# A change to a kernel

A Trainium2 kernel in Tile for eight cores. Each change is traced through the code before it is run; then its result is given, and at the end why.

## The inputs

From the reference program:

~~~python
D_MODEL = 1024
BATCH = 1
SEQ = 512
DEPTH = 2
GRID_W = 64
CTX_LEN = 256
ROPE_DIM = 64
ROPE_BASE = 10000.0
EPS = 1e-6
HG_HEADS = 4
HG_DIM = 128
HG_W = HG_HEADS * HG_DIM
MLA_HEADS = 4
MLA_NOPE = 128
MLA_ROPE = ROPE_DIM
MLA_V = 128
MLA_Q_RANK = 384
MLA_KV_RANK = 256
DA_HEADS = 4
DA_DIM = ROPE_DIM
DA_V = 2 * DA_DIM
RT_HEADS = 4
RT_K = ROPE_DIM
RT_V = 128
MLP_HIDDEN = 4 * D_MODEL
CHUNK = 64
Q_BLOCK = 128
ADA_STD = 0.5
N_EVEN = (DEPTH + 1) // 2
N_ODD = DEPTH // 2
A_SPLITS = (HG_W, HG_W, HG_W, HG_W, HG_W, MLA_Q_RANK, MLA_KV_RANK, MLA_ROPE)
C_SPLITS = (DA_HEADS * 2 * DA_DIM, DA_HEADS * 2 * DA_DIM, DA_HEADS * DA_V,
            RT_HEADS * RT_K, RT_HEADS * RT_K, RT_HEADS * RT_V, RT_HEADS * RT_V)
A_IN = sum(A_SPLITS)
C_IN = sum(C_SPLITS)
MIX_W = HG_W + MLA_HEADS * MLA_V
kernel_name = "hybrid_hgrn2_mla_diffattn_retnet_dit"
~~~

The reference program's inputs, by name, type and shape, before any split over the cores:

~~~text
x: bfloat16 [1, 512, 1024]
c: bfloat16 [1, 1024]
ctx: bfloat16 [1, 256, 1024]
c_ctx: bfloat16 [1024]
ada_w: bfloat16 [2, 1024, 6144]
ada_b: bfloat16 [2, 6144]
norm_w: bfloat16 [2, 2, 1024]
w_o: bfloat16 [2, 1024, 1024]
mlp_w1: bfloat16 [2, 1024, 4096]
mlp_w2: bfloat16 [2, 4096, 1024]
a_w_in: bfloat16 [1, 1024, 3264]
hg_lb: bfloat16 [1, 2, 512]
hg_norm: bfloat16 [1, 128]
mla_q_norm: bfloat16 [1, 384]
mla_kv_norm: bfloat16 [1, 256]
mla_w_uq: bfloat16 [1, 384, 768]
mla_w_ukv: bfloat16 [1, 256, 1024]
mla_qk_q: bfloat16 [1, 192]
mla_qk_k: bfloat16 [1, 192]
c_w_in: bfloat16 [1, 1024, 3072]
da_lambda: bfloat16 [1, 4, 64]
da_qk_q: bfloat16 [1, 64]
da_qk_k: bfloat16 [1, 64]
da_subln: bfloat16 [1, 128]
rt_decay: bfloat16 [1, 2, 4]
rt_norm: bfloat16 [1, 128]
~~~

## The kernel

This version passes the check below. Parts that the changes do not touch are left out, as marked.

~~~python
import math
import numpy as np
import ml_dtypes
import concourse.bass as bass
from concourse import mybir
BF = mybir.dt.bfloat16
F32 = mybir.dt.float32
F16 = mybir.dt.float16
ACT = mybir.ActivationFunctionType
ALU = mybir.AluOpType
AX = mybir.AxisListType
ALL = ("core_a", "core_b", "hbm")
GROUPS = [list(range(8))]
EPS = 1e-6
NAT = [0, 1, 2, 4, 3, 5]
def input_shard_spec():
    return {
        "norm_w": (None, None, ALL),
        "w_o": (None, None, ALL),
        "mlp_w1": (None, None, ALL),
        "mlp_w2": (None, ALL, None),
    }
def _tables():
    t = np.arange(128)
    lv = [64, 32, 16, 8, 4, 2, 1]
    M = np.zeros((128, 8, 128), np.float32)
    K = np.zeros((128, 8, 128), np.float32)
# ... lines 28 to 36 left out
    TK = (t[:, None] > t[None]).astype(np.float32)
    TK = np.concatenate([TK, np.ones((128, 1), np.float32), np.zeros((128, 7), np.float32)], 1)
# ... lines 39 to 51 left out
    sgn = np.tile(np.repeat([-1.0, 1.0], 16), 2).astype(np.float32)
# ... lines 53 to 68 left out
def kernel(tc, ins, outs):
    nc = tc.nc
    V, S, PE, G, SP = nc.vector, nc.scalar, nc.tensor, nc.gpsimd, nc.sync
# ... lines 72 to 78 left out
    t_idf = nc.inline_tensor(np.eye(128).astype(np.float32), name="idf")
# ... lines 80 to 84 left out
    h_v, d_v = ps_v // 2, ps_v % 2
    from contextlib import ExitStack
    with ExitStack() as es:
# ... lines 88 to 92 left out
        def T(shape, dt, name, tag=None):
            return sb.tile(shape, dt, name=name, tag=tag or name)
        def M(shape, dt, name, tag=None):
            return cur[0].tile(shape, dt, name=name, tag=tag or name)
        def X(shape, dt, tag, bufs=None):
            return cur[1].tile(shape, dt, name=tag, tag=tag, **({"bufs": bufs} if bufs else {}))
        def W(shape, dt, tag, bufs=None):
            return wk.tile(shape, dt, name=tag, tag=tag, **({"bufs": bufs} if bufs else {}))
        def PA(dt=F32):
            return psa.tile([128, 512 if dt == F32 else 1024], dt, name="pa", tag="pa")
        def PB(dt=F32):
            return psb.tile([128, 1024 if dt == F32 else 2048], dt, name="pb", tag="pb")
# ... lines 105 to 111 left out
        idf = T([128, 128], F32, "idf_s")
# ... lines 113 to 116 left out
        def load_ada(l, s, eng):
            pp = ps_sp if eng is SP else ps_act
            eng.dma_start(out=ada[l][s], in_=ins["ada_w"][l].rearrange("(k p) n -> p k n", p=128)[:, :, bass.ds(pp * 128 + s * 1024, 128)])
        xr = [T([128, 2, 1024], BF, f"xr{p}", f"R4{p}") for p in range(3)]
        xin = ins["x"][0].rearrange("(a b p) f -> b p a f", b=2, p=128)
        S.dma_start(out=rows[0:8, :], in_=ins["c"][0].rearrange("(k p) -> k p", p=128))
        S.dma_start(out=rows[8:16, :], in_=ins["c_ctx"][:].rearrange("(k p) -> k p", p=128))
        S.dma_start(out=idb[:], in_=t_idb[:])
        S.dma_start(out=rows[16:20, :], in_=ins["norm_w"][:].rearrange("a b f -> (a b) f"))
        load_ada(0, 1, SP)
        load_ada(0, 0, SP)
        SP.dma_start(out=rows[20:32, :], in_=ins["ada_b"][:].rearrange("l (s f) -> (l s) f", f=1024)[:, bass.ds(ps_sp * 128, 128)])
        SP.dma_start(out=xr[0][:], in_=ins["ctx"][0].rearrange("(c p) f -> p c f", p=128))
        SP.dma_start(out=xr[1][:], in_=xin[0])
        SP.dma_start(out=xr[2][:], in_=xin[1])
# ... lines 132 to 134 left out
        SP.dma_start(out=idf[:], in_=t_idf[:])
        def in_weights(src):
            for dst, off in ((w_lat[:], lat_off), (w_hg[:, :, 0:128], 512 + d_sp * 512 + h_sp * 128),
                             (w_hg[:, :, 128:256], 1536 + h_sp * 128), (w_hg[:, :, 256:384], h_sp * 128), (w_hg[:, :, 384:512], 2048 + h_sp * 128)):
                V.tensor_copy(dst[:, 0, 0:1], src)
                SP.dma_start(out=dst, in_=awin[:, :, bass.ds(off, 128)])
# ... lines 141 to 166 left out
        def load_layer0():
            wos[0], w1s[0] = T([128, 8, 128], BF, "wo0"), T([128, 8, 512], BF, "w1_0")
            for t, name in ((wos, "w_o"), (w1s, "mlp_w1")):
                SP.dma_start(out=t[0][:], in_=ins[name][0].rearrange("(k p) n -> p k n", p=128))
# ... lines 171 to 173 left out
        w_ckv = T([128, 8, 448], BF, "w_ckv", "wa")
        w_cq = T([128, 8, 192], BF, "w_cq", "wc")
        w_cg = T([128, 8, 128], BF, "w_cg", "wb")
# ... lines 177 to 190 left out
        def table_loads(src):
            for t in (gr[:, 0, 0:1], gr[:, 1, 0:1], lamr[:, 0, 0:1], decr[:, 0:1], distt_s[:, 0:1]):
                V.tensor_copy(t, src)
            SP.dma_start(out=gr[:, 0, :], in_=ins["da_qk_q"][0].partition_broadcast(128))
            SP.dma_start(out=gr[:, 1, :], in_=ins["da_qk_k"][0].partition_broadcast(128))
            SP.dma_start(out=distt_s[:], in_=t_dist[bass.ds(d_sp, 1)].rearrange("a p f -> p (a f)"))
            SP.dma_start(out=lamr[:].rearrange("p a b -> p (a b)"), in_=ins["da_lambda"][0].rearrange("a b -> (a b)").partition_broadcast(128))
            SP.dma_start(out=decr[:], in_=ins["rt_decay"][0][:, bass.ds(h_sp, 1)].rearrange("a b -> (a b)").partition_broadcast(128))
# ... lines 199 to 205 left out
        def rstd(o, i, n):
            S.activation(o, i, ACT.Ln, bias=epsc[:], scale=1.0 / n)
            S.activation(o, o, ACT.Exp, scale=-0.5)
        def times_sigmoid(o, x, n):
            e = W([128, n], F32, "silu_e")
            S.activation(e[:], x, ACT.Exp, scale=-1.0)
            S.activation(e[:], e[:], ACT.Ln, bias=1.0)
            S.activation(e[:], e[:], ACT.Exp, scale=-1.0)
            V.tensor_tensor(o, x, e[:], ALU.mult)
        def silu(o, src, n):
            t = W([128, n], F32, "silu_t")
            V.tensor_scalar(t[:], src, -80.0, None, ALU.max)
            times_sigmoid(o, t[:], n)
        group = {}
        def open_group(bufs, n):
            group["cm"] = tc.collective(replica_groups=GROUPS, shared_outs=bufs, sems=n)
            group["cc"] = group["cm"].__enter__()
            group["i"] = 0
            group["open"] = []
        def arrive(dst):
            for e in list(group["open"]):
                if e[0] is dst:
                    e[1].wait_inc(e[2], e[3], acquire=[dst[:]], expected_ns=e[4])
                    group["open"].remove(e)
        def close_group():
            for e in list(group["open"]):
                arrive(e[0])
            group["cm"].__exit__(None, None, None)
        def bcast_all(tile, src, pat, rearr=False):
            cc, dst = group["cc"], tile[:]
            r = cc.sems[group["i"]]
            group["i"] += 1
            kw = {"rearrange": pat} if rearr else {"repeat": pat}
            inc = cc.remote_dma_broadcast_einops(dst, src, remote_sem=r, **kw)
            n = 1
            for d in dst.shape:
                n *= d
            group["open"].append((tile, cc, r, inc, 1500 + n * 2 // 330))
        def ag(dst, src):
            n = len(src.shape) - 1
            ax = " ".join("abcd"[:n])
            bcast_all(dst, src, f"R p {ax} -> S p R {ax}")
        def a2a(dst, src):
            n = len(src.shape) - 2
            ax = " ".join("abcd"[:n])
            bcast_all(dst, src, f"R p S {ax} -> S p R {ax}", rearr=True)
# ... lines 252 to 257 left out
        sub_s = T([128, 1], F32, "sub_s")
        cols2 = T([128, 32], F32, "cols2")
        lam_init = 0.8 - 0.6 * math.exp(-0.3 * 1)
        mod = [T([128, 6, 2], F32, f"mod{l}") for l in range(2)]
        amul = [T([128, 2, 2], F32, f"amul{l}") for l in range(2)]
        def mod_raw(l, ss):
            pm = PA()
            for s in ss:
                for k in range(8):
                    PE.matmul(pm[:, 2 * s:2 * s + 2], lhsT=ada[l][s][:, k, :], rhs=scT[:].rearrange("p (v k) -> p k v", v=2)[:, k, :], start=k == 0, stop=k == 7)
            a, b = ss[0], ss[-1] + 1
            V.tensor_tensor(mod[l][:, a:b, :], pm[:, 2 * a:2 * b].rearrange("p (s v) -> p s v", v=2),
                            cols[:, 20 + 6 * l + a:20 + 6 * l + b].unsqueeze(2).to_broadcast([128, b - a, 2]), ALU.add)
        def mod_derive(l, ss):
            if 5 in ss:
                V.tensor_scalar(g2x[l][:], mod[l][:, 5, :], 16.0, None, ALU.mult)
            for i in range(2):
                if 3 * i + 1 in ss:
                    V.tensor_scalar(amul[l][:, i, :], mod[l][:, 3 * i + 1, :], 1.0, cols[:, 16 + 2 * l + i:17 + 2 * l + i], ALU.add, ALU.mult)
        def modulation(l, ss):
            mod_raw(l, ss)
            mod_derive(l, ss)
        def load_ada1():
            t = T([128, 8, 4, 128], BF, "ada1b", "w2_0")
            ada[1] = [T([128, 8, 128], BF, f"ada1_{i}", f"adas{i}")[:] for i in range(2)] + [t[:, :, i] for i in range(4)]
            for s in range(6):
                load_ada(1, s, SP)
# ... lines 285 to 288 left out
        mods = T([128, 4], F32, "mods")
        V.tensor_copy(mods[:, 0:2], amul[0][:, 0, :])
        V.tensor_copy(mods[:, 2:4], mod[0][:, 0, :])
        ag(modg, mods[:])
        close_group()
        sh16 = T([128, 8, 2], F16, "sh16")
        in_weights(mods[:, 0:1])
        second_loads()
        def lanes(gens, width):
            gens, active = list(gens), []
            while gens or active:
                while gens and len(active) < width:
                    active.append(gens.pop(0))
                for g in list(active):
                    try:
                        next(g)
                    except StopIteration:
                        active.remove(g)
        xo = [T([128, 256], F32, f"xo{p}") for p in range(3)]
        xT = [T([128, 8, 256], BF, f"xT{p}", f"R3{p}") for p in range(3)]
        XH = [T([128, 8, 256], F16, f"XH{p}", f"R1{p}") for p in range(3)]
        rs0 = M([128, 6], F32, "rs0")
        Rb = M([128, 768], F32, "Rb")
        for p in range(3):
# ... lines 313 to 315 left out
            for hf in range(2):
# ... lines 317 to 320 left out
                V.tensor_copy(xT[p][:, 4 * hf:4 * hf + 4, :].rearrange("p a b -> p (a b)"), px[:])
            V.tensor_copy(xo[p][:], xT[p][:, bass.ds(ps_v, 1), :].rearrange("p a b -> p (a b)"))
        rstd(rs0[:], rs0[:], 1024)
        for p in range(3):
            pR = PA()
            for c in range(2):
                PE.matmul(pR[:, c * 128:c * 128 + 128], lhsT=rs0[:, 2 * p + c:2 * p + c + 1].to_broadcast([128, 128]), rhs=idf[:], start=True, stop=True)
            S.copy(Rb[:, p * 256:p * 256 + 256], pR[:, 0:256])
        whl = [W([128, 2, 8, 128], F16, "w2s") for v in range(2)]
        def lat_weights(v):
            for k in range(8):
                S.activation(whl[v][:, 0, k, :], w_lat[:, k, :], ACT.Copy, scale=modg[:, k, v:v + 1])
                V.scalar_tensor_tensor(whl[v][:, 1, k, :], w_lat[:, k, :], modg[:, k, v:v + 1], whl[v][:, 0, k, :], ALU.mult, ALU.subtract)
        def scale_x(p):
            v = 1 if p == 0 else 0
            for k in range(8):
                if k % 4 == 3:
                    S.activation(XH[p][:, k, :], xT[p][:, k, :], ACT.Copy, scale=modg[:, k, v:v + 1])
                else:
                    V.tensor_scalar(XH[p][:, k, :], xT[p][:, k, :], modg[:, k, v:v + 1], None, ALU.mult)
        V.tensor_copy(sh16[:], modg[:, :, 2:4])
# ... lines 342 to 344 left out
        def shift_zv():
            for v in range(2):
                pb = PA()
                for k in range(8):
                    PE.matmul(pb[:, 0:256], lhsT=sh16[:, k, v:v + 1].to_broadcast([128, 128]), rhs=w_hg[:, k, 0:256], start=k == 0, stop=k == 7)
                S.copy(bzv[:, v, :], pb[:, 0:256])
        bcol = M([128, 3, 2], F32, "bcol")
        def shift_col(i, ws):
            pb = PA()
            for k in range(8):
                PE.matmul(pb[:, 0:2], lhsT=ws[:, k, :], rhs=sh16[:, k, :], start=k == 0, stop=k == 7)
            V.tensor_copy(bcol[:, i, :], pb[:, 0:2])
        shift_col(0, w_lat[:])
        pr2 = PA(BF)
        PE.transpose(pr2[:, 0:32], rows2[:], idb[0:32, 0:32])
        V.tensor_copy(cols2[:], pr2[:, 0:32])
        V.tensor_scalar(sub_s[:], cols2[:, 7:8], 1.0 - lam_init, None, ALU.mult)
        latg = M([128, 1], F32, "latg")
        V.tensor_copy(latg[:], cols2[:, bass.ds(lat_gi, 1)])
        blg = M([128, 2], F32, "blg")
        V.tensor_scalar(blg[:], bcol[:, 0, :], latg[:], None, ALU.mult)
        def silu_b(o, src, R, i, v, n):
            t = W([128, n], F32, "silu_t")
            V.tensor_tensor(t[:], src, R, ALU.mult)
            V.tensor_scalar(t[:], t[:], bcol[:, i, v:v + 1], -80.0, ALU.add, ALU.max)
            yield
            times_sigmoid(o, t[:], n)
        def stat_start(xoa, sgt):
            sq = W([128, 256], BF, "nsq", 2)
            S.activation(sq[:], xoa, ACT.Square)
            pq = PA()
            for c in range(2):
                PE.matmul(pq[:, c:c + 1], lhsT=sq[:, c * 128:c * 128 + 128], rhs=ones_c[:], start=True, stop=True)
            ss = W([128, 2], F32, "nss", 3)
            V.tensor_copy(ss[:], pq[:, 0:2])
            ag(sgt, ss[:])
        def stat_end(sgt):
            arrive(sgt)
            tot = W([128, 2], F32, "ntot", 3)
            V.tensor_reduce(tot[:], sgt[:].rearrange("p r c -> p c r"), AX.X, ALU.add)
            rstd(tot[:], tot[:], 1024)
            pR = PA()
            for c in range(2):
                PE.matmul(pR[:, c * 128:c * 128 + 128], lhsT=tot[:, c:c + 1].to_broadcast([128, 128]), rhs=idf[:], start=True, stop=True)
            return pR
        def scale_send(xoa, l, i, p, hdst):
            v = 1 if p == 0 else 0
            hm = W([128, 256], F16, "nhm", 2)
            V.tensor_scalar(hm[:], xoa, amul[l][:, i, v:v + 1], None, ALU.mult)
            ag(hdst, hm[:])
        def norm_send(pR, xoa, l, i, p, hdst):
            v = 1 if p == 0 else 0
            xn = W([128, 256], F32, "nxn", 3)
            V.tensor_tensor(xn[:], pR[:, 0:256], xoa, ALU.mult)
            hm = W([128, 256], F16, "nhm", 2)
            V.tensor_scalar(hm[:], xn[:], amul[l][:, i, v:v + 1], mod[l][:, 3 * i, v:v + 1], ALU.mult, ALU.add)
            ag(hdst, hm[:])
        def rope_tab(dst_c, dst_s, cc, ssn, g, ns):
            V.tensor_tensor(dst_c, cc, g.unsqueeze(1).to_broadcast([128, ns, 64]), ALU.mult)
            gs = g.rearrange("p (a b c) -> p a b c", a=2, b=2)
            for b in range(2):
                for a in range(2):
                    o = a * 32 + b * 16
                    V.tensor_tensor(dst_s[:, :, o:o + 16], ssn[:, :, o:o + 16],
                                    gs[:, a, 1 - b, :].unsqueeze(1).to_broadcast([128, ns, 16]), ALU.mult)
        ropo = T([128, 2, 3, 64], F32, "ropo")
        mk_c = M([128, 6, 64], F32, "mk_c"); mk_s = M([128, 6, 64], F32, "mk_s")
        mq_c = M([128, 3, 64], F32, "mq_c"); mq_s = M([128, 3, 64], F32, "mq_s")
        def rope_tables():
            for p in range(3):
                V.tensor_copy(ropo[:, :, p, :], rope[:, :, bass.ds(d_v + 2 * p, 1), :].rearrange("p a b c -> p a (b c)"))
            rope_tab(mk_c[:], mk_s[:], rope[:, 0], rope[:, 1], gn[:, 1, 128:192], 6)
            rope_tab(mq_c[:], mq_s[:], ropo[:, 0], ropo[:, 1], gn[:, 0, 128:192], 3)
        LH = [T([128, 8, 256], F16, f"LH{p}", f"R4{p}") for p in range(3)]
        LL = [T([128, 8, 256], F16, f"LL{p}", f"R2{p}") for p in range(3)]
        LSQ = [M([128, 8, 2], F32, f"LSQ{p}") for p in range(3)]
        orx = [M([128, 8, 128], F16, f"orx{p}") for p in range(3)]
        open_group([t[:] for t in LH + LL + LSQ + orx], 12)
        qT = M([128, 768], F16, "hqT")
        kT = M([128, 768], F16, "hkT")
# ... lines 425 to 428 left out
        def lat_lane(p):
            v = 1 if p == 0 else 0
            pl = PA()
            for i in range(2):
# ... lines 433 to 436 left out
            yield
            sq = W([128, 256], BF, "nsq", 2)
            S.activation(sq[:], t[:], ACT.Square, bias=bcol[:, 0, v:v + 1])
            lm = X([128, 2, 256], F16, "kk")
            S.activation(lm[:, 0, :], t[:], ACT.Identity, scale=latg[:], bias=blg[:, v:v + 1])
            V.tensor_scalar(t[:], t[:], latg[:], blg[:, v:v + 1], ALU.mult, ALU.add)
            ag(LH[p], lm[:, 0, :])
            yield
            V.tensor_tensor(lm[:, 1, :], t[:], lm[:, 0, :], ALU.subtract)
            ag(LL[p], lm[:, 1, :])
            pq = PA()
            for c in range(2):
                PE.matmul(pq[:, c:c + 1], lhsT=sq[:, c * 128:c * 128 + 128], rhs=ones_c[:], start=True, stop=True)
            lsqm = X([128, 2], F32, "lsqm")
            V.tensor_copy(lsqm[:], pq[:, 0:2])
            ag(LSQ[p], lsqm[:])
        def hgp_lane(p):
            v = 1 if p == 0 else 0
            zt = X([128, 2, 128], F32, "kvs")
            for c in range(2):
# ... lines 457 to 459 left out
                r = rs0[:, 2 * p + c:2 * p + c + 1]
                V.scalar_tensor_tensor(zt[:, c, :], pz[:, 0:128], r, bzv[:, v, 0:128], ALU.mult, ALU.add)
                V.scalar_tensor_tensor(vN[:, 2 * p + c, :], pz[:, 128:256], r, bzv[:, v, 128:256], ALU.mult, ALU.add)
            yield
            z = zt[:]
            sl = slice(2 * p, 2 * p + 2)
            az = W([128, 2, 128], F32, "silu_e")
            S.activation(az[:], z, ACT.Abs)
            S.activation(az[:], az[:], ACT.Exp, scale=-1.0)
            S.activation(az[:], az[:], ACT.Ln, bias=1.0)
            gg = X([128, 2, 128], F32, "kkf")
            V.scalar_tensor_tensor(gg[:], z, 0.0, az[:], ALU.min, ALU.subtract)
            yield
            V.tensor_scalar(gN[:, sl, :], gg[:], -60000.0, None, ALU.max)
            V.tensor_tensor(gg[:], gg[:], z, ALU.subtract)
            S.activation(kN[:, sl, :], gg[:], ACT.Exp)
            yield
            pk = PA(F16)
            for c in range(2):
                PE.transpose(pk[:, c * 128:c * 128 + 128], kN[:, 2 * p + c, :], idh[:])
            S.copy(kT[:, p * 256:p * 256 + 256], pk[:, 0:256])
        def hgq_lane(p):
            v = 1 if p == 0 else 0
            pq = PA()
            for k in range(8):
                PE.matmul(pq[:, 0:256], lhsT=w_hg[:, k, 256:384], rhs=XH[p][:, k, :], start=k == 0, stop=k == 7)
            yield from silu_b(qT[:, p * 256:p * 256 + 256], pq[:, 0:256], Rb[:, p * 256:p * 256 + 256], 1, v, 256)
        def gate_lane(p):
            v = 1 if p == 0 else 0
            pg = PA()
            for k in range(8):
                PE.matmul(pg[:, 0:256], lhsT=w_hg[:, k, 384:512], rhs=XH[p][:, k, :], start=k == 0, stop=k == 7)
            yield from silu_b(gT[:, p, :], pg[:, 0:256], Rb[:, p * 256:p * 256 + 256], 2, v, 256)
        KV = M([128, 6, 128], F32, "KV")
        DEC = M([128, 6], F32, "DEC")
        QH = M([128, 6, 128], F16, "QH")
# ... lines 496 to 533 left out
        SIN = M([128, 6, 128], F16, "SIN")
        state = [None]
        def hg_states(i0, i1):
# ... lines 537 to 539 left out
            A_ = [0, 1, 2, 4, 3, 5]
            B_ = [1, 0, 5, 3, 4, 2]
# ... lines 542 to 549 left out
        YG = [None] * 3
        Y = [T([128, 2, 128], F16, f"Y{p}") for p in range(3)]
# ... lines 552 to 566 left out
        def hg_out(p):
# ... lines 568 to 576 left out
            R = X([128, 128], F32, "oR")
# ... lines 578 to 580 left out
            V.tensor_tensor(Y[p][:, 0, :], of[:], gT[:, p, bass.ds(d_v * 128, 128)], ALU.mult)
        def rope_apply(dst, x, tc_, ts_, n, w, tag):
            t2 = X([128, n, w], F32, tag + "2")
            V.tensor_tensor(dst, x, tc_, ALU.mult)
            xs = x.rearrange("p n (a b c) -> p n a b c", b=2, c=16)
            t2s = t2[:].rearrange("p n (a b c) -> p n a b c", b=2, c=16)
            tss = ts_.rearrange("p n (a b c) -> p n a b c", b=2, c=16)
            for b in range(2):
                V.tensor_tensor(t2s[:, :, :, b, :], xs[:, :, :, 1 - b, :], tss[:, :, :, b, :], ALU.mult)
            V.tensor_tensor(dst, dst, t2[:], ALU.add)
        LT = M([128, 6, 2], F32, "LT")
# ... lines 592 to 597 left out
        def rstd_q():
            q6 = X([128, 3, 2], F32, "q6", 1)
            for p in range(3):
                V.tensor_reduce(q6[:, p, :], LSQ[p][:, 0:3, :].rearrange("p r c -> p c r"), AX.X, ALU.add)
            V.tensor_copy(LTo[:].unsqueeze(2), q6[:, :, bass.ds(d_v, 1)])
            rstd(LTo[:], LTo[:], 384)
# ... lines 604 to 659 left out
        def mq_lane():
# ... lines 661 to 665 left out
            for p in range(3):
                LO = X([128, 2, 3, 128], F16, "LO", 1)
# ... lines 668 to 703 left out
        def softmax(ps, n, scale):
            m = X([128, 1], F32, "smm", 4)
            V.tensor_reduce(m[:], ps[:, 0:n], AX.X, ALU.max)
            V.tensor_scalar(m[:], m[:], -scale, None, ALU.mult)
            P = X([128, 768], F16, "qd", smbufs[0])
            r = X([128, 1], F32, "smr", 4)
            S.activation(P[:, 0:n], ps[:, 0:n], ACT.Exp, bias=m[:], scale=scale, accum_out=r[:])
            V.reciprocal(r[:], r[:])
            return P, r
        def pv(po, P, ns, vt):
            pt = PA(F16)
            for s in range(ns):
                PE.transpose(pt[:, s * 128:s * 128 + 128], P[:, s * 128:s * 128 + 128], idh[:])
            PT = W([128, 768], F16, "w2s")
            V.tensor_copy(PT[:, 0:ns * 128], pt[:, 0:ns * 128])
            for s in range(ns):
                PE.matmul(po, lhsT=vt[:, s, :], rhs=PT[:, s * 128:s * 128 + 128], start=s == 0, stop=s == ns - 1)
# ... lines 721 to 737 left out
        lanes([lat_lane(p) for p in range(3)], 2)
# ... lines 739 to 744 left out
        lanes([f(p) for p in range(3) for f in (hgp_lane, hgq_lane, gate_lane)], 3)
        rope_tables()
        def mod_lane():
            modulation(0, [2, 3, 4, 5])
            load_ada1()
            yield
        lanes([hgc_lane(0), hgc_lane(1), mk_lane(0)], 3)
        lanes([hgc_lane(2), mq_lane(), mk_lane(1), mod_lane()], 3)
        late_loads(KV[:, 2, 0:1])
        hg_states(0, 6)
        def send_lane():
            for p in range(3):
                hg_send(p)
                yield
        lanes([send_lane(), mk_lane(2)], 2)
        modulation(1, [0, 1, 2, 3, 4, 5])
        w2s_[0] = T([128, 4, 1024], BF, "w2_0")
        SP.dma_start(out=w2s_[0][:], in_=ins["mlp_w2"][0].rearrange("(k p) n -> p k n", p=128))
        lanes([att_lane(p) for p in range(3)], 3)
        close_group()
        YG = [T([128, 8, 2, 128], F16, f"YG{p}", f"R1{p}") for p in range(3)]
        Hm = [T([128, 8, 256], F16, f"Hm{p}", f"R2{p}") for p in range(3)]
        RV = [T([128, 8, 256], F16, f"RV{p}", f"R3{p}") for p in range(3)]
        H1 = [T([128, 8, 256], F16, f"H1{p}", f"R4{p}") for p in range(3)]
        nsg = [T([128, 8, 2], F32, f"nsg{i}") for i in range(6)]
        shg = T([128, 8, 8], F16, "shg")
        open_group([t[:] for t in YG + Hm + RV + H1 + nsg + [shg]], 19)
        def y_lane(p):
            yield from hg_out(p)
            ag(YG[p], Y[p][:])
        lanes([y_lane(p) for p in range(3)], 3)
        shm = T([128, 8], F16, "shm")
        V.memset(shm[:], 0.0)
        for i, (l, j) in enumerate(((0, 3), (1, 0), (1, 3))):
            V.tensor_copy(shm[:, 2 * i:2 * i + 2], mod[l][:, j, :])
        ag(shg, shm[:])
        mx.close()
        mbias = [T([128, 4, 2], F32, f"mbias{l}") for l in range(2)]
        def mlp_bias(l):
            pb = PA()
            for mt in range(4):
                for k in range(8):
                    PE.matmul(pb[:, 2 * mt:2 * mt + 2], lhsT=w1s[l][:, k, mt * 128:mt * 128 + 128], rhs=shg[:, k, 4 * l:4 * l + 2], start=k == 0, stop=k == 7)
            S.activation(mbias[l][:].rearrange("p a b -> p (a b)"), pb[:, 0:8], ACT.Copy, scale=0.25)
        def proj_mlp(l, p, yg, H2, rv, sgt):
            wo, w1, w2 = wos, w1s, w2s_
            v = 1 if p == 0 else 0
            arrive(yg)
            po = PA()
            yv = yg[:].rearrange("p (h f) w t -> p h f w t", f=2)
            for k in range(8):
                PE.matmul(po[:, 0:256], lhsT=wo[l][:, k, :], rhs=yv[:, k % 4, :, k // 4, :], start=k == 0, stop=k == 7)
            V.scalar_tensor_tensor(xo[p][:], po[:, 0:256], mod[l][:, 2, v:v + 1], xo[p][:], ALU.mult, ALU.add)
            scale_send(xo[p][:], l, 1, p, H2)
            stat_start(xo[p][:], sgt)
            yield
            pR = stat_end(sgt)
            Rt = W([128, 256], F32, "nxn", 3)
            S.copy(Rt[:], pR[:, 0:256])
            arrive(H2)
            hid = W([128, 4, 256], F16, "hid")
            for m in range(2):
                ph = PA()
                for mm in range(2):
                    mt = 2 * m + mm
                    for k in range(8):
                        PE.matmul(ph[:, mm * 256:mm * 256 + 256], lhsT=w1[l][:, k, mt * 128:mt * 128 + 128], rhs=H2[:, k, :], start=k == 0, stop=k == 7)
                hn = X([128, 2, 256], F32, "hn")
                V.tensor_tensor(hn[:], ph[:].rearrange("p (a b) -> p a b", a=2), Rt[:].unsqueeze(1).to_broadcast([128, 2, 256]), ALU.mult)
                rl = W([128, 512], F16, "rl")
                for mm in range(2):
                    S.activation(rl[:, mm * 256:mm * 256 + 256], hn[:, mm, :], ACT.Relu, scale=0.25, bias=mbias[l][:, 2 * m + mm, v:v + 1])
                V.tensor_tensor(hid[:, 2 * m:2 * m + 2, :].rearrange("p a b -> p (a b)"), rl[:], rl[:], ALU.mult)
            if l == 0:
                if p == 0:
                    table_loads(hid[:, 0, 0:1])
                load_next(p, hid)
            yield
            src = W([128, 8, 256], F16, "w2s")
            for f in range(4):
                pf = PA()
                for ff in range(2):
                    ft = 2 * f + ff
                    for k in range(4):
                        PE.matmul(pf[:, ff * 256:ff * 256 + 256], lhsT=w2[l][:, k, ft * 128:ft * 128 + 128], rhs=hid[:, k, :], start=k == 0, stop=k == 3)
                dst = src[:, 2 * f:2 * f + 2, :].rearrange("p a b -> p (a b)")
                if f % 2:
                    S.copy(dst, pf[:])
                else:
                    V.tensor_copy(dst, pf[:])
            a2a(rv, src[:])
            yield
            arrive(rv)
            pr_ = PA()
            for r in range(8):
                PE.matmul(pr_[:, 0:256], lhsT=idh[:], rhs=rv[:, r, :], start=r == 0, stop=r == 7)
            V.scalar_tensor_tensor(xo[p][:], pr_[:, 0:256], g2x[l][:, v:v + 1], xo[p][:], ALU.mult, ALU.add)
        def layer0_tail(p):
            yield from proj_mlp(0, p, YG[p], Hm[p], RV[p], nsg[p])
            stat_start(xo[p][:], nsg[3 + p])
            yield
            norm_send(stat_end(nsg[3 + p]), xo[p][:], 1, 0, p, H1[p])
        mx = ExitStack()
        smbufs[0] = 4
        cur[0] = mx.enter_context(tc.sbuf_pool(name="m1", bufs=1))
        cur[1] = mx.enter_context(tc.sbuf_pool(name="x1", bufs=2))
        wos[1], w1s[1], w2s_[1] = M([128, 8, 128], BF, "wo1"), M([128, 8, 512], BF, "w1_1"), M([128, 4, 1024], BF, "w2_1")
        def load_next(p, src):
            t, name = ((wos, "w_o"), (w1s, "mlp_w1"), (w2s_, "mlp_w2"))[p]
            V.tensor_copy(t[1][:, 0, 0:1], src[:, 0, 0:1])
            SP.dma_start(out=t[1][:], in_=ins[name][1].rearrange("(k p) n -> p k n", p=128))
        def interleave(gens, order):
            for i in order:
                next(gens[i], None)
        tails = [layer0_tail(p) for p in range(3)]
        interleave(tails, [0, 1, 2])
        arrive(shg)
        mlp_bias(0)
        interleave(tails, [0, 1, 0, 1, 2, 0, 2, 1, 0, 2, 1, 2])
        close_group()
        ck_c = M([128, 6, 192], F32, "ck_c"); ck_s = M([128, 6, 192], F32, "ck_s")
        cq_c = M([128, 2, 192], F32, "cq_c"); cq_s = M([128, 2, 192], F32, "cq_s")
        rope_tab(ck_c[:, :, 0:64], ck_s[:, :, 0:64], rope[:, 0], rope[:, 1], gr[:, 1, :], 6)
        V.tensor_copy(ck_c[:, :, 64:128], ck_c[:, :, 0:64])
        V.tensor_copy(ck_s[:, :, 64:128], ck_s[:, :, 0:64])
        V.tensor_scalar(ck_c[:, :, 128:192], rope[:, 0], 0.125, None, ALU.mult)
        V.tensor_scalar(ck_s[:, :, 128:192], rope[:, 1], 0.125, None, ALU.mult)
        rope_tab(cq_c[:, :, 0:64], cq_s[:, :, 0:64], ropo[:, 0, 1:3], ropo[:, 1, 1:3], gr[:, 0, :], 2)
        V.tensor_copy(cq_c[:, :, 64:128], cq_c[:, :, 0:64])
        V.tensor_copy(cq_s[:, :, 64:128], cq_s[:, :, 0:64])
        V.tensor_copy(cq_c[:, :, 128:192], ropo[:, 0, 1:3])
        V.tensor_copy(cq_s[:, :, 128:192], ropo[:, 1, 1:3])
        lp = M([128, 2, 64], F32, "lp")
        lamv = M([128, 2], F32, "lamv")
        V.tensor_tensor(lp[:], lamr[:].rearrange("p (a b) c -> p a b c", b=2)[:, :, 0, :], lamr[:].rearrange("p (a b) c -> p a b c", b=2)[:, :, 1, :], ALU.mult)
        V.tensor_reduce(lamv[:], lp[:], AX.X, ALU.add)
        S.activation(lamv[:], lamv[:], ACT.Exp)
        nlam = M([128, 1], F32, "nlam")
# ... lines 883 to 886 left out
        S.activation(l1[:], decr[:], ACT.Abs)
        S.activation(l1[:], l1[:], ACT.Exp, scale=-1.0)
        S.activation(l1[:], l1[:], ACT.Ln, bias=1.0)
        V.scalar_tensor_tensor(lg[:], decr[:], 0.0, l1[:], ALU.min, ALU.subtract)
        DT = M([128, 6, 256], F16, "DT")
# ... lines 892 to 896 left out
        for s in range(6):
            e1 = W([128, 256], F32, "silu_e")
            e2 = W([128, 256], F32, "silu_t")
            if s < 2:
                S.activation(e1[:], dv_[:, s, :], ACT.Exp, scale=lg[:, 0:1])
                S.activation(e2[:], dv_[:, s, :], ACT.Exp, scale=nlg[:], bias=c768[:])
            else:
                for e, sg, op, col in ((e1, 1.0, ALU.is_ge, 0), (e2, -1.0, ALU.is_le, 1)):
                    t0 = W([128, 256], F32, "nxn", 3)
                    V.tensor_scalar(t0[:], dv_[:, s, :], sg, 0.0, ALU.mult, ALU.max)
                    S.activation(t0[:], t0[:], ACT.Exp, scale=lg[:, col:col + 1])
                    V.scalar_tensor_tensor(e[:], dv_[:, s, :], 0.0, t0[:], op, ALU.mult)
            V.tensor_tensor(DT[:, s, :], e1[:], e2[:], ALU.add)
        dkT = M([128, 768], F16, "dkT")
        rkT = M([64, 768], F16, "rkT")
        cV = M([128, 6, 256], F16, "cV")
        dqT = M([128, 2, 128], F16, "dqT")
        rqT = M([64, 2, 128], F16, "rqT")
        rg = M([128, 2, 128], F32, "rg")
        Ho = M([128, 8, 2, 128], F16, "Ho")
        def qk_side(x, n, tc_, ts_, dstT, dstR, tag):
            sq = X([128, n, 128], F32, tag + "sq")
            S.activation(sq[:], x[:, :, 0:128], ACT.Square)
            rs = X([128, n, 3], F32, tag + "rs")
            V.memset(rs[:], 1.0)
            V.tensor_reduce(rs[:, :, 0:2], sq[:].rearrange("p n (a b) -> p n a b", a=2), AX.X, ALU.add)
            rstd(rs[:, :, 0:2], rs[:, :, 0:2], 64)
            t = X([128, n, 192], F32, tag + "t")
            rope_apply(t[:], x, tc_, ts_, n, 192, tag + "r")
            kk = X([128, n, 192], F16, tag + "kk")
            V.tensor_tensor(kk[:].rearrange("p n (a b) -> p n a b", a=3), t[:].rearrange("p n (a b) -> p n a b", a=3),
                            rs[:].unsqueeze(3).to_broadcast([128, n, 3, 64]), ALU.mult)
            pt = PA(F16)
            for c in range(n):
                PE.transpose(pt[:, c * 128:c * 128 + 128], kk[:, c, 0:128], idh[:])
                PE.transpose(pt[0:64, 256 + c * 128:384 + c * 128], kk[:, c, 128:192], idh[:])
            S.copy(dstT, pt[:, 0:n * 128])
            V.tensor_copy(dstR, pt[0:64, 256:256 + n * 128])
        for p in range(3):
            arrive(H1[p])
            pk = PB()
            for c in range(2):
                for k in range(8):
                    PE.matmul(pk[:, c * 512:c * 512 + 448], lhsT=H1[p][:, k, c * 128:c * 128 + 128], rhs=w_ckv[:, k, :], start=k == 0, stop=k == 7)
            kv = pk[:].rearrange("p (c n) -> p c n", c=2)
            S.copy(cV[:, 2 * p:2 * p + 2, :], kv[:, :, 192:448])
            qk_side(kv[:, :, 0:192], 2, ck_c[:, 2 * p:2 * p + 2, :], ck_s[:, 2 * p:2 * p + 2, :],
                    dkT[:, p * 256:p * 256 + 256], rkT[:, p * 256:p * 256 + 256], "ck")
            if p:
                V.tensor_copy(Ho[:, :, p - 1, :], H1[p][:, :, bass.ds(d_v * 128, 128)])
                pq = PA()
                for k in range(8):
                    PE.matmul(pq[:, 0:192], lhsT=Ho[:, k, p - 1, :], rhs=w_cq[:, k, :], start=k == 0, stop=k == 7)
                qk_side(pq[:, 0:192].unsqueeze(1), 1, cq_c[:, p - 1:p, :], cq_s[:, p - 1:p, :], dqT[:, p - 1, :], rqT[:, p - 1, :], "cq")
        pg = PA()
        for k in range(8):
            PE.matmul(pg[:, 0:256], lhsT=w_cg[:, k, :], rhs=Ho[:, k].rearrange("p a b -> p (a b)"), start=k == 0, stop=k == 7)
        silu(rg[:].rearrange("p a b -> p (a b)"), pg[:, 0:256], 256)
        Y1 = [M([128, 2, 128], F16, f"Y1{q}") for q in range(2)]
        YH = [T([128, 8, 2, 128], F16, f"YH{q}", f"R1{q}") for q in range(2)]
        Hm1 = [T([128, 8, 256], F16, f"Hn{q}", f"R2{q}") for q in range(2)]
        RV1 = [T([128, 8, 256], F16, f"RW{q}", f"R3{q}") for q in range(2)]
        fg = [T([128, 8, 2, 128], BF, f"fg{q}", f"R4{q}") for q in range(2)]
        nsg1 = [T([128, 8, 2], F32, f"nsh{i}") for i in range(2)]
        open_group([t[:] for t in YH + Hm1 + RV1 + fg + nsg1], 10)
        AR = M([128, 6, 256], F16, "AR")
        for s2 in range(3):
            pr_ = PA()
            for c in range(2):
                s = 2 * s2 + c
                PE.matmul(pr_[:, c * 256:c * 256 + 256], lhsT=rkT[:, s * 128:s * 128 + 128], rhs=rqT[:].rearrange("p a b -> p (a b)"), start=True, stop=True)
            V.tensor_tensor(AR[:, 2 * s2:2 * s2 + 2, :].rearrange("p a b -> p (a b)"), pr_[:], DT[:, 2 * s2:2 * s2 + 2, :].rearrange("p a b -> p (a b)"), ALU.mult)
        pro = PA()
        for s in range(6):
            PE.matmul(pro[:, 0:256], lhsT=cV[:, s, 128:256], rhs=AR[:, s, :], start=s == 0, stop=s == 5)
        def head_norm(dst, src, n, gcol, gate, tag):
            sq = X([128, n], BF, tag + "q")
            S.activation(sq[:], src, ACT.Square)
            pn = PA()
            PE.matmul(pn[:, 0:n], lhsT=ones_m[:], rhs=sq[:], start=True, stop=True)
            R = X([128, n], F32, tag + "R")
            rstd(R[:], pn[:, 0:n], 128)
            if gate is not None:
                V.tensor_tensor(R[:], R[:], gate, ALU.mult)
            V.scalar_tensor_tensor(dst, src, gcol, R[:], ALU.mult, ALU.mult)
        yr = M([128, 256], F16, "yr")
        head_norm(yr[:], pro[:, 0:256], 256, cols2[:, 8:9], rg[:].rearrange("p a b -> p (a b)"), "rn")
        for q in range(2):
            Ps = []
            for c in range(2):
                ps = PB()
                for a, b in ((0, 512), (512, 768)):
                    PE.matmul(ps[:, a:b], lhsT=dqT[64 * c:64 * c + 64, q, :], rhs=dkT[64 * c:64 * c + 64, a:b], start=True, stop=True)
                Ps.append(softmax(ps, 768, 0.125))
            (P0, r0), (P1, r1) = Ps
            V.tensor_tensor(r1[:], r1[:], nlam[:], ALU.mult)
            V.tensor_scalar(P0[:], P0[:], r0[:], None, ALU.mult)
            V.scalar_tensor_tensor(P0[:], P1[:], r1[:], P0[:], ALU.mult, ALU.add)
            po = PA()
            pv(po[:, 0:128], P0, 6, cV[:, :, 0:128])
            head_norm(Y1[q][:, 0, :], po[:, 0:128], 128, sub_s[:], None, "dn")
            V.tensor_copy(Y1[q][:, 1, :], yr[:, q * 128:q * 128 + 128])
            ag(YH[q], Y1[q][:])
        mlp_bias(1)
        def layer1_tail(q):
            p = q + 1
            yield from proj_mlp(1, p, YH[q], Hm1[q], RV1[q], nsg1[q])
            xb = W([128, 256], F16, "xb")
            V.tensor_copy(xb[:], xo[p][:])
            pt = PA(F16)
            for c in range(2):
                PE.transpose(pt[:, c * 128:c * 128 + 128], xb[:, c * 128:c * 128 + 128], idh[:])
            xt = W([128, 2, 128], BF, "xt")
            V.tensor_copy(xt[:].rearrange("p a b -> p (a b)"), pt[:, 0:256])
            ag(fg[q], xt[:])
            yield
            arrive(fg[q])
            for c in range(2):
                r0 = (2 * c + q) * 128
                (SP if c else S).dma_start(out=out[0, r0:r0 + 128, :].rearrange("t (r f) -> t r f", r=8), in_=fg[q][:, :, c, :])
        interleave([layer1_tail(q) for q in range(2)], [0, 1] * 6)
        close_group()
        mx.close()
~~~

## The check

Each version is built for the chip and then run in the instruction-level simulator with its race detector on. The run must end, and the outputs must be finite and agree with the reference within bounds. A version can fail by a data race, a semaphore race, a deadlock, NaN or inf, wrong values, a read of memory that it has not written, or a refusal by the build. The simulator fills memory that was never written with NaN and refuses most reads of bytes that still belong to an earlier tile. Tile gives a tile its slot at its first write; tiles of one tag take their slots in the order in which the code first writes them, while other ready work may be reordered; a deadlock over slots is found when the kernel is built. The race detector takes semaphore waits and drains, with what follows from them, as order. Queue order serves between TensorE's matmuls and transposes, except in the row-tile case below; on another engine it does not order a compute instruction's write after an earlier compute instruction's read, whatever the distance. It also counts as data races, when nothing orders them, two engines on one PSUM bank and 32-partition quadrant, reads included; two matmuls from different row tiles of one tiling mode into one bank and quadrant; and two Pool instructions in which different Q7 cores both read or both write the same 16 partitions, the cores being counted from each operand's start partition. A wait on an engine's compute instruction covers its earlier compute instructions. Most reads of SBUF or PSUM bytes last written under another tensor's name are refused, padding included.

## Change 1, to the kernel above

~~~diff
--- before.py
+++ after.py
@@ -378,11 +378,13 @@
             ss = W([128, 2], F32, "nss", 3)
             V.tensor_copy(ss[:], pq[:, 0:2])
             ag(sgt, ss[:])
-        def stat_end(sgt):
+        def stat_tok(sgt, tot):
             arrive(sgt)
-            tot = W([128, 2], F32, "ntot", 3)
             V.tensor_reduce(tot[:], sgt[:].rearrange("p r c -> p c r"), AX.X, ALU.add)
             rstd(tot[:], tot[:], 1024)
+        def stat_end(sgt):
+            tot = W([128, 2], F32, "ntot", 3)
+            stat_tok(sgt, tot)
             pR = PA()
             for c in range(2):
                 PE.matmul(pR[:, c * 128:c * 128 + 128], lhsT=tot[:, c:c + 1].to_broadcast([128, 128]), rhs=idf[:], start=True, stop=True)
@@ -391,13 +393,6 @@
             v = 1 if p == 0 else 0
             hm = W([128, 256], F16, "nhm", 2)
             V.tensor_scalar(hm[:], xoa, amul[l][:, i, v:v + 1], None, ALU.mult)
-            ag(hdst, hm[:])
-        def norm_send(pR, xoa, l, i, p, hdst):
-            v = 1 if p == 0 else 0
-            xn = W([128, 256], F32, "nxn", 3)
-            V.tensor_tensor(xn[:], pR[:, 0:256], xoa, ALU.mult)
-            hm = W([128, 256], F16, "nhm", 2)
-            V.tensor_scalar(hm[:], xn[:], amul[l][:, i, v:v + 1], mod[l][:, 3 * i, v:v + 1], ALU.mult, ALU.add)
             ag(hdst, hm[:])
         def rope_tab(dst_c, dst_s, cc, ssn, g, ns):
             V.tensor_tensor(dst_c, cc, g.unsqueeze(1).to_broadcast([128, ns, 64]), ALU.mult)
@@ -841,9 +836,8 @@
             V.scalar_tensor_tensor(xo[p][:], pr_[:, 0:256], g2x[l][:, v:v + 1], xo[p][:], ALU.mult, ALU.add)
         def layer0_tail(p):
             yield from proj_mlp(0, p, YG[p], Hm[p], RV[p], nsg[p])
+            scale_send(xo[p][:], 1, 0, p, H1[p])
             stat_start(xo[p][:], nsg[3 + p])
-            yield
-            norm_send(stat_end(nsg[3 + p]), xo[p][:], 1, 0, p, H1[p])
         mx = ExitStack()
         smbufs[0] = 4
         cur[0] = mx.enter_context(tc.sbuf_pool(name="m1", bufs=1))
@@ -860,8 +854,7 @@
         interleave(tails, [0, 1, 2])
         arrive(shg)
         mlp_bias(0)
-        interleave(tails, [0, 1, 0, 1, 2, 0, 2, 1, 0, 2, 1, 2])
-        close_group()
+        interleave(tails, [0, 1, 0, 1, 2, 0, 2, 1, 2])
         ck_c = M([128, 6, 192], F32, "ck_c"); ck_s = M([128, 6, 192], F32, "ck_s")
         cq_c = M([128, 2, 192], F32, "cq_c"); cq_s = M([128, 2, 192], F32, "cq_s")
         rope_tab(ck_c[:, :, 0:64], ck_s[:, :, 0:64], rope[:, 0], rope[:, 1], gr[:, 1, :], 6)
@@ -914,89 +907,151 @@
         rqT = M([64, 2, 128], F16, "rqT")
         rg = M([128, 2, 128], F32, "rg")
         Ho = M([128, 8, 2, 128], F16, "Ho")
+        bk = M([128, 2, 448], F32, "bk")
+        bq = M([128, 192], F32, "bq")
+        bg = M([128, 1], F32, "bg")
+        for v in (1, 0):
+            pb = PA()
+            for k in range(8):
+                PE.matmul(pb[:, 0:448], lhsT=shg[:, k, 2 + v:3 + v].to_broadcast([128, 128]), rhs=w_ckv[:, k, :], start=k == 0, stop=k == 7)
+            S.copy(bk[:, v, :], pb[:, 0:448])
+        pb = PA()
+        for k in range(8):
+            PE.matmul(pb[:, 0:192], lhsT=shg[:, k, 2:3].to_broadcast([128, 128]), rhs=w_cq[:, k, :], start=k == 0, stop=k == 7)
+        for k in range(8):
+            PE.matmul(pb[:, 256:257], lhsT=w_cg[:, k, :], rhs=shg[:, k, 2:3], start=k == 0, stop=k == 7)
+        S.copy(bq[:], pb[:, 0:192])
+        S.copy(bg[:], pb[:, 256:257])
         def qk_side(x, n, tc_, ts_, dstT, dstR, tag):
             sq = X([128, n, 128], F32, tag + "sq")
             S.activation(sq[:], x[:, :, 0:128], ACT.Square)
+            t = X([128, n, 192], F32, tag + "t")
+            if ts_ is None:
+                V.tensor_tensor(t[:], x, tc_, ALU.mult)
+            else:
+                rope_apply(t[:], x, tc_, ts_, n, 192, tag + "r")
             rs = X([128, n, 3], F32, tag + "rs")
             V.memset(rs[:], 1.0)
             V.tensor_reduce(rs[:, :, 0:2], sq[:].rearrange("p n (a b) -> p n a b", a=2), AX.X, ALU.add)
             rstd(rs[:, :, 0:2], rs[:, :, 0:2], 64)
-            t = X([128, n, 192], F32, tag + "t")
-            rope_apply(t[:], x, tc_, ts_, n, 192, tag + "r")
+            yield
             kk = X([128, n, 192], F16, tag + "kk")
             V.tensor_tensor(kk[:].rearrange("p n (a b) -> p n a b", a=3), t[:].rearrange("p n (a b) -> p n a b", a=3),
                             rs[:].unsqueeze(3).to_broadcast([128, n, 3, 64]), ALU.mult)
+            yield
             pt = PA(F16)
             for c in range(n):
                 PE.transpose(pt[:, c * 128:c * 128 + 128], kk[:, c, 0:128], idh[:])
                 PE.transpose(pt[0:64, 256 + c * 128:384 + c * 128], kk[:, c, 128:192], idh[:])
             S.copy(dstT, pt[:, 0:n * 128])
-            V.tensor_copy(dstR, pt[0:64, 256:256 + n * 128])
-        for p in range(3):
+            S.copy(dstR, pt[0:64, 256:256 + n * 128])
+        tok = [M([128, 2], F32, f"tok{p}") for p in range(3)]
+        tokq = M([128, 2], F32, "tokq")
+        def kv_lane(p):
+            v = 1 if p == 0 else 0
             arrive(H1[p])
             pk = PB()
             for c in range(2):
                 for k in range(8):
                     PE.matmul(pk[:, c * 512:c * 512 + 448], lhsT=H1[p][:, k, c * 128:c * 128 + 128], rhs=w_ckv[:, k, :], start=k == 0, stop=k == 7)
-            kv = pk[:].rearrange("p (c n) -> p c n", c=2)
-            S.copy(cV[:, 2 * p:2 * p + 2, :], kv[:, :, 192:448])
-            qk_side(kv[:, :, 0:192], 2, ck_c[:, 2 * p:2 * p + 2, :], ck_s[:, 2 * p:2 * p + 2, :],
-                    dkT[:, p * 256:p * 256 + 256], rkT[:, p * 256:p * 256 + 256], "ck")
+            stat_tok(nsg[3 + p], tok[p])
+            yield
+            kvn = X([128, 2, 192], F32, "kvn")
+            for c in range(2):
+                r = tok[p][:, c:c + 1]
+                V.scalar_tensor_tensor(kvn[:, c, :], pk[:, c * 512:c * 512 + 192], r, bk[:, v, 0:192], ALU.mult, ALU.add)
+                V.scalar_tensor_tensor(cV[:, 2 * p + c, :], pk[:, c * 512 + 192:c * 512 + 448], r, bk[:, v, 192:448], ALU.mult, ALU.add)
             if p:
                 V.tensor_copy(Ho[:, :, p - 1, :], H1[p][:, :, bass.ds(d_v * 128, 128)])
-                pq = PA()
+                V.tensor_copy(tokq[:, p - 1:p], tok[p][:, bass.ds(d_v, 1)])
+            yield
+            yield from qk_side(kvn[:], 2, ck_c[:, 2 * p:2 * p + 2, :], ck_s[:, 2 * p:2 * p + 2, :] if p else None,
+                               dkT[:, p * 256:p * 256 + 256], rkT[:, p * 256:p * 256 + 256], "ck")
+        def q_lane():
+            pq = PA()
+            for q in range(2):
                 for k in range(8):
-                    PE.matmul(pq[:, 0:192], lhsT=Ho[:, k, p - 1, :], rhs=w_cq[:, k, :], start=k == 0, stop=k == 7)
-                qk_side(pq[:, 0:192].unsqueeze(1), 1, cq_c[:, p - 1:p, :], cq_s[:, p - 1:p, :], dqT[:, p - 1, :], rqT[:, p - 1, :], "cq")
-        pg = PA()
-        for k in range(8):
-            PE.matmul(pg[:, 0:256], lhsT=w_cg[:, k, :], rhs=Ho[:, k].rearrange("p a b -> p (a b)"), start=k == 0, stop=k == 7)
-        silu(rg[:].rearrange("p a b -> p (a b)"), pg[:, 0:256], 256)
+                    PE.matmul(pq[:, q * 192:q * 192 + 192], lhsT=Ho[:, k, q, :], rhs=w_cq[:, k, :], start=k == 0, stop=k == 7)
+            qn = X([128, 2, 192], F32, "kvn")
+            for q in range(2):
+                V.scalar_tensor_tensor(qn[:, q, :], pq[:, q * 192:q * 192 + 192], tokq[:, q:q + 1], bq[:], ALU.mult, ALU.add)
+            yield
+            yield from qk_side(qn[:], 2, cq_c[:], cq_s[:], dqT[:].rearrange("p a b -> p (a b)"), rqT[:].rearrange("p a b -> p (a b)"), "ck")
+        def gate1_lane():
+            pg = PA()
+            for k in range(8):
+                PE.matmul(pg[:, 0:256], lhsT=w_cg[:, k, :], rhs=Ho[:, k].rearrange("p a b -> p (a b)"), start=k == 0, stop=k == 7)
+            for q in range(2):
+                PE.matmul(pg[:, 256 + q * 128:384 + q * 128], lhsT=tokq[:, q:q + 1].to_broadcast([128, 128]), rhs=idf[:], start=True, stop=True)
+            Rq = W([128, 256], F32, "nxn", 3)
+            S.copy(Rq[:], pg[:, 256:512])
+            yield
+            t = W([128, 256], F32, "silu_t")
+            V.tensor_tensor(t[:], pg[:, 0:256], Rq[:], ALU.mult)
+            V.tensor_scalar(t[:], t[:], bg[:], -80.0, ALU.add, ALU.max)
+            yield
+            times_sigmoid(rg[:].rearrange("p a b -> p (a b)"), t[:], 256)
+        lanes([kv_lane(0), kv_lane(1), kv_lane(2), q_lane()], 2)
+        close_group()
         Y1 = [M([128, 2, 128], F16, f"Y1{q}") for q in range(2)]
         YH = [T([128, 8, 2, 128], F16, f"YH{q}", f"R1{q}") for q in range(2)]
         Hm1 = [T([128, 8, 256], F16, f"Hn{q}", f"R2{q}") for q in range(2)]
         RV1 = [T([128, 8, 256], F16, f"RW{q}", f"R3{q}") for q in range(2)]
-        fg = [T([128, 8, 2, 128], BF, f"fg{q}", f"R4{q}") for q in range(2)]
+        fg = [[T([128, 8, 128], BF, f"fg{q}{c}", ("R40", "R41", "R42", "R12")[2 * q + c]) for c in range(2)] for q in range(2)]
         nsg1 = [T([128, 8, 2], F32, f"nsh{i}") for i in range(2)]
-        open_group([t[:] for t in YH + Hm1 + RV1 + fg + nsg1], 10)
-        AR = M([128, 6, 256], F16, "AR")
-        for s2 in range(3):
-            pr_ = PA()
-            for c in range(2):
-                s = 2 * s2 + c
-                PE.matmul(pr_[:, c * 256:c * 256 + 256], lhsT=rkT[:, s * 128:s * 128 + 128], rhs=rqT[:].rearrange("p a b -> p (a b)"), start=True, stop=True)
-            V.tensor_tensor(AR[:, 2 * s2:2 * s2 + 2, :].rearrange("p a b -> p (a b)"), pr_[:], DT[:, 2 * s2:2 * s2 + 2, :].rearrange("p a b -> p (a b)"), ALU.mult)
-        pro = PA()
-        for s in range(6):
-            PE.matmul(pro[:, 0:256], lhsT=cV[:, s, 128:256], rhs=AR[:, s, :], start=s == 0, stop=s == 5)
+        open_group([t[:] for t in YH + Hm1 + RV1 + fg[0] + fg[1] + nsg1], 12)
         def head_norm(dst, src, n, gcol, gate, tag):
-            sq = X([128, n], BF, tag + "q")
+            sq = X([128, n], BF, tag + "q", 1 if gate is not None else 2)
             S.activation(sq[:], src, ACT.Square)
+            yield
             pn = PA()
             PE.matmul(pn[:, 0:n], lhsT=ones_m[:], rhs=sq[:], start=True, stop=True)
-            R = X([128, n], F32, tag + "R")
+            R = X([128, n], F32, tag + "R", 1 if gate is not None else 2)
             rstd(R[:], pn[:, 0:n], 128)
+            yield
             if gate is not None:
                 V.tensor_tensor(R[:], R[:], gate, ALU.mult)
             V.scalar_tensor_tensor(dst, src, gcol, R[:], ALU.mult, ALU.mult)
-        yr = M([128, 256], F16, "yr")
-        head_norm(yr[:], pro[:, 0:256], 256, cols2[:, 8:9], rg[:].rearrange("p a b -> p (a b)"), "rn")
-        for q in range(2):
+        def ret_lane():
+            AR = M([128, 6, 256], F16, "AR")
+            for s2 in range(3):
+                pr_ = PA()
+                for c in range(2):
+                    s = 2 * s2 + c
+                    PE.matmul(pr_[:, c * 256:c * 256 + 256], lhsT=rkT[:, s * 128:s * 128 + 128], rhs=rqT[:].rearrange("p a b -> p (a b)"), start=True, stop=True)
+                V.tensor_tensor(AR[:, 2 * s2:2 * s2 + 2, :].rearrange("p a b -> p (a b)"), pr_[:], DT[:, 2 * s2:2 * s2 + 2, :].rearrange("p a b -> p (a b)"), ALU.mult)
+                yield
+            pro = PA()
+            for s in range(6):
+                PE.matmul(pro[:, 0:256], lhsT=cV[:, s, 128:256], rhs=AR[:, s, :], start=s == 0, stop=s == 5)
+            osb = M([128, 256], F32, "osb")
+            S.copy(osb[:], pro[:, 0:256])
+            yield
+            yr = M([128, 2, 128], F16, "yr")
+            yield from head_norm(yr[:].rearrange("p a b -> p (a b)"), osb[:], 256, cols2[:, 8:9], rg[:].rearrange("p a b -> p (a b)"), "rn")
+            for q in range(2):
+                V.tensor_copy(Y1[q][:, 1, :], yr[:, q, :])
+        def da_lane(q):
             Ps = []
             for c in range(2):
                 ps = PB()
                 for a, b in ((0, 512), (512, 768)):
                     PE.matmul(ps[:, a:b], lhsT=dqT[64 * c:64 * c + 64, q, :], rhs=dkT[64 * c:64 * c + 64, a:b], start=True, stop=True)
                 Ps.append(softmax(ps, 768, 0.125))
+                yield
             (P0, r0), (P1, r1) = Ps
             V.tensor_tensor(r1[:], r1[:], nlam[:], ALU.mult)
-            V.tensor_scalar(P0[:], P0[:], r0[:], None, ALU.mult)
+            S.activation(P0[:], P0[:], ACT.Copy, scale=r0[:])
             V.scalar_tensor_tensor(P0[:], P1[:], r1[:], P0[:], ALU.mult, ALU.add)
+            yield
             po = PA()
             pv(po[:, 0:128], P0, 6, cV[:, :, 0:128])
-            head_norm(Y1[q][:, 0, :], po[:, 0:128], 128, sub_s[:], None, "dn")
-            V.tensor_copy(Y1[q][:, 1, :], yr[:, q * 128:q * 128 + 128])
+            osb = X([128, 128], F32, "dosb")
+            S.copy(osb[:], po[:, 0:128])
+            yield
+            yield from head_norm(Y1[q][:, 0, :], osb[:], 128, sub_s[:], None, "dn")
             ag(YH[q], Y1[q][:])
+        lanes([ret_lane(), da_lane(0), gate1_lane(), da_lane(1)], 4)
         mlp_bias(1)
         def layer1_tail(q):
             p = q + 1
@@ -1008,12 +1063,13 @@
                 PE.transpose(pt[:, c * 128:c * 128 + 128], xb[:, c * 128:c * 128 + 128], idh[:])
             xt = W([128, 2, 128], BF, "xt")
             V.tensor_copy(xt[:].rearrange("p a b -> p (a b)"), pt[:, 0:256])
-            ag(fg[q], xt[:])
-            yield
-            arrive(fg[q])
-            for c in range(2):
+            for c in range(2):
+                ag(fg[q][c], xt[:, c, :])
+            yield
+            for c in range(2):
+                arrive(fg[q][c])
                 r0 = (2 * c + q) * 128
-                (SP if c else S).dma_start(out=out[0, r0:r0 + 128, :].rearrange("t (r f) -> t r f", r=8), in_=fg[q][:, :, c, :])
+                (SP if c else S).dma_start(out=out[0, r0:r0 + 128, :], in_=fg[q][c][:].rearrange("p r f -> p (r f)"))
         interleave([layer1_tail(q) for q in range(2)], [0, 1] * 6)
         close_group()
         mx.close()
~~~

### Trace

1. Hunks in order.
 - `stat_end` splits into `stat_tok(sgt, tot)` and a wrapper.
 - `norm_send` is removed.
 - `layer0_tail` now does `scale_send` into `H1[p]`, then `stat_start` into `nsg[3 + p]`, with one yield fewer.
 - The tails' `interleave` order shrinks and `close_group()` moves below the new lanes.
 - `bk`, `bq`, `bg` are built from `shg` columns 2 and 3 through PA tiles.
 - `qk_side` becomes a generator; `tok`, `tokq`, `kv_lane`, `q_lane`, `gate1_lane` appear, `kv_lane` and `q_lane` run by `lanes([...], 2)`.
 - `fg` becomes four tiles on tags R40, R41, R42, R12; the group takes 12 semaphores.
 - `head_norm`, `ret_lane`, `da_lane` become generators run by `lanes(..., 4)`.
 - The output DMAs read `fg[q][c]`.

2. Does the shorter `interleave` finish all tails? `proj_mlp` yields after `stat_start`, after the hidden part and after `a2a`: three yields, and `layer0_tail` adds none, so four `next` calls finish a tail. The first call gives one each. `[0, 1, 0, 1, 2, 0, 2, 1, 2]` holds three 0s, three 1s and three 2s. Four each: complete.

3. Do semaphore counts still match? The first group passes 3 YG, 3 Hm, 3 RV, 3 H1, 6 nsg and shg, which is 19, and the sends are 3 + 3 + 3 + 3 + 6 + 1 = 19. The second sends YH 2, Hn 2, RW 2, nsh 2, fg 4 = 12, equal to the constant. `H1[p]` and `nsg[3 + p]` are arrived inside `kv_lane`, before the moved `close_group()`. `shg` was arrived before `mlp_bias(0)`, so the bias matmuls that read it have their wait.

4. Is the bias algebra right? The old value was x·R·amul + shift, then times W. The new one sends x·amul, multiplies the product by `tok` (rstd over 1024) and adds shift·W. `shm[:, 2i:2i+2]` with i = 1 is (layer 1, j 0), so columns 2 and 3 carry v = 0 and 1, and `shg[:, k, 2 + v:3 + v]` matches. `bq` and `bg` use v = 0, the latent one, as p = 1 and 2 do. In the shared `pb` the second group's start at column 256 clears only written-bits of the bank; the Trainium skill states that the data stay, and the 192 columns are already complete. This holds.

5. PSUM in `kv_lane`: `pk` is held from call 1 to call 2, and two lanes hold two PB tiles. The number of PB buffers is not printed, but two lanes of width 2 read theirs before a third begins. X pool `kvn` has 2 buffers for two lanes. No cycle shows.

6. Who writes `Ho` and `tokq`, and is that before `q_lane` reads them? Writers: `V.tensor_copy(Ho[:, :, p - 1, :], ...)` and `V.tensor_copy(tokq[:, p - 1:p], ...)`, in `kv_lane` after its first yield, only for p = 1 (index 0) and p = 2 (index 1). Readers: `q_lane`, before any yield, loops `for q in range(2)` over `lhsT=Ho[:, k, q, :]` and then `tokq[:, q:q + 1]`. Calls per `kv_lane`: yield 1 after `stat_tok`, yield 2 after the copies, yields 3 and 4 inside `qk_side`, and the fifth call ends it.

7. The run of `lanes([kv_lane(0), kv_lane(1), kv_lane(2), q_lane()], 2)`:
 - Round 1: active is kv0, kv1; each does call 1.
 - Round 2: call 2 of both; kv1 writes `Ho[:, :, 0, :]` and `tokq[:, 0:1]`.
 - Rounds 3 and 4: calls 3 and 4.
 - Round 5: call 5 of both raises StopIteration, and both are removed.
 - Round 6: the fill loop appends kv2 and `q_lane` together. kv2 does call 1 only: arrive, `pk`, `stat_tok`. Then `q_lane` call 1 issues the matmuls for q = 0 and for q = 1, with `Ho[:, k, 1, :]`, and the `scalar_tensor_tensor` with `tokq[:, 1:2]`.
 - Round 7: kv2 call 2 writes `Ho[:, :, 1, :]` and `tokq[:, 1:2]`.
 The read is traced one round before the write.

8. Could some other line close this? `Ho` is a fresh `M` tile in the `m1` pool; its only printed writer is the copy in `kv_lane`. `tokq` is likewise made just above, without a memset. Dependencies follow the order in which the code traces instructions: the q = 1 read has no earlier writer of those bytes, and the later copy is ordered after the read as write-after-read. So scheduling cannot repair it; it is wrong on every schedule. The bytes of half 1 were either never written (NaN) or written under a tile of the earlier pool, since `mx.close()` freed one before `m1` opened. Either way the read is of memory this tile has not written.

9. The second `lanes`, width 4: `gate1_lane` writes `rg` in its call 3, while `ret_lane` reads it as `gate` in call 7 (three score calls, `pro`, then two `head_norm` yields). `Y1[q][:, 1, :]` is written in `ret_lane` call 7, and `da_lane(0)` does its `ag` in its call 7, later in the same round because `ret_lane` stands first in the list. Four P tiles of tag "qd" meet `smbufs[0]` = 4, and "smr" has 4. These orders hold, so the first lanes are the odd one out.

10. `fg` tiles: each is 8·128·2 = 2048 bytes on 4096-byte tags whose earlier tiles (`H1`, `YG[2]`) have been read by then. `fg[q][c]` is arrived before its DMA. `S.activation(P0[:], P0[:], ACT.Copy, scale=r0[:])` takes a [128,1] pointer scale, which ScalarE allows. `S.copy(dstR, pt[0:64, ...])` reads PSUM and writes SBUF, legal too. The space total cannot be formed from the printed lines, and growth of a few KiB (`bk` 3584, `bq` 768, `osb` 1024 and others) leaves only a modest doubt.

11. Weighing: the certain fault is the read of `Ho[:, k, 1, :]` in round 6, met when the q = 1 matmuls execute, before any wrong value or NaN could reach an output; `tokq[:, 1:2]` follows at once. A build refusal over space is possible but unsupported. The forecast is a read of memory not yet written, in `q_lane`.

Verdict before the run: it reads memory that it has not written, or goes out of bounds (chance of passing: 3 in 100).

### Result

The version read memory that it had not written, or went out of bounds.

~~~text
concourse.bass_interp.WorkerFailure: Worker process crashed during simulation: 1 (exit code 1), 2 (exit code 1), 4 (exit code 1), 5 (exit code 1), 6 (exit code 1), 7 (exit code 1), 8 (exit code 1)
Worker 1 raised RuntimeError: Attempt to read data for sbuf tensor Ho_2243 (id: 342) accessed memory that's potentially conflicting with
- mkR_462 (line 96, id: 106)
(The other workers' errors are in this exception's `raised`, and on stderr.)
~~~

## Trying a fix

Step 7 found this fault: worker 1's refused `Ho_2243` read is `q_lane`'s `Ho[:, k, 1, :]`, whose bytes still belong to `mkR_462`. A first `yield` in `q_lane` traces it after `kv_lane(2)`'s copies of `Ho` and `tokq`, keeping both lanes interleaved.

~~~diff
--- before.py
+++ after.py
@@ -969,4 +969,5 @@
                                dkT[:, p * 256:p * 256 + 256], rkT[:, p * 256:p * 256 + 256], "ck")
         def q_lane():
+            yield
             pq = PA()
             for q in range(2):
~~~

In round 6 `q_lane` now only yields. In round 7 `kv_lane(2)` stands first in `active`, so its copies into `Ho` and `tokq` are traced before the q = 1 reads and Tile orders them. No tile, semaphore or byte is added, and `pq` is still written and read within one call. The remaining risk is a fault hidden behind this one: the untouched-by-rope context keys rest on left-out tables, and the later lanes have not yet run. Chance of passing: 88 in 100.

The patched version passed the check.

The run confirms that one leading `yield` cures the fault and that the check finds no second one behind it; the patched version was not run on a chip. No part of the change is undone: `q_lane` only starts one round later, still beside `kv_lane(2)`. The cure leans on `kv_lane(2)` standing first in `active` and making its copies by its second call; a separate `lanes([q_lane()], 1)` after the three `kv_lane` generators would not, but would give up the interleaved tracing.

## Why change 1 failed

Tile orders accesses as the code traces them, so the later copy becomes a write after the read and cannot supply it. That such a read is refused comes from the check. Before the change one loop body traced each copy into `Ho` just ahead of the matmuls on that half, and `tokq` did not exist. By the code a chip would be harmed too: the matmul would consume stale bytes, giving wrong queries (not run).

The trace in hindsight. Steps 6 to 8 decided it: the five calls per `kv_lane` and the fill of round 6 agree with the code. Step 8 left open "never written (NaN) or written under a tile of the earlier pool"; the message settles it as the second. Step 10's "modest doubt" about space is settled as well, since the patched version adds only a `yield` and keeps every tile. The counts in steps 2, 3 and 9 hold: four calls per tail, 19 and 12 sends, call 7 for the gate read and for the `ag`. Step 5 went without the unprinted number of PB buffers.

To carry over. When straight code becomes generators run by `lanes`, count the yields of each producer and the round in which a consumer is admitted: a consumer listed last can still start beside the final producer and be traced before its write.
